# A change to a kernel

A Trainium2 kernel in Tile. Each change is traced through the code before it is run; then its result is given, and at the end why.

## The inputs

From the reference program:

~~~python
D_MODEL = 1024
BATCH = 1
SEQ = 256
DEPTH = 1
N_HEADS = 8
HEAD_DIM = 128
ATTN_WIDTH = N_HEADS * HEAD_DIM
ROPE_THETA = 10000.0
IDX_HEADS = 8
IDX_DIM = 64
IDX_TOPK_MAX = 256
Q_BLOCK = 32
SGU_GROUPS = 8
SGU_WIDTH = 1024
SGU_GROUP_DIM = SGU_WIDTH // SGU_GROUPS
CHUNK = 128
N_GROUPS = 4
EXPERTS_PER_GROUP = 8
N_EXPERTS = N_GROUPS * EXPERTS_PER_GROUP
TOP_K_INNER = 2
D_EXPERT = 256
NORM_EPS = 1e-6
SPLIT_SIZES = (ATTN_WIDTH, ATTN_WIDTH, ATTN_WIDTH,
               IDX_HEADS * IDX_DIM, IDX_DIM, IDX_HEADS,
               SGU_WIDTH, SGU_WIDTH,
               D_MODEL, D_MODEL)
D_IN_PROJ = sum(SPLIT_SIZES)
HEAD_DIM_2 = 64
A_HEADS = 4
B_HEADS = 4
C_HEADS = 8
C_KV_HEADS = 2
A_W = A_HEADS * HEAD_DIM_2
B_W = B_HEADS * HEAD_DIM_2
C_QW = C_HEADS * HEAD_DIM_2
C_KVW = C_KV_HEADS * HEAD_DIM_2
N_BRANCH = 3
IN_SIZES = (A_W, A_W, A_W, B_W, B_W, B_W, B_HEADS, C_QW, C_KVW, C_KVW, D_MODEL, D_MODEL, D_MODEL)
IN_COLS = sum(IN_SIZES)
MOBA_BLOCK = 256
def setup_inputs(seed=0):
    out = dict(first_inputs(seed))
    for name, value in second_inputs(seed + 1).items():
        if name != "x":
            out[name + "_2"] = value
    return out
def setup_inputs(seed=0):
    import zlib
    import numpy as np
    out = dict(_drawn_inputs(seed))
    spreads = {}
    factors = {'sgu_norm_g': 2.796,
     'b_router_group': 4.862,
     'b_router_expert': 3.831,
     'ln1_2': 2.712,
     'sinks_2': 5.041,
     'conv_b_2': 3.824,
     'ln2_2': 3.273}
    for name, (base, spread) in spreads.items():
        noise = np.random.default_rng([zlib.crc32(name.encode()), seed]).standard_normal(out[name].shape)
        drawn = base * np.exp(spread * noise) if base else spread * noise
        out[name] = __import__('jax').numpy.asarray(drawn.astype(out[name].dtype))
    for name, factor in factors.items():
        out[name] = (out[name] * factor).astype(out[name].dtype)
    return out
~~~

## The kernel

This version passes the check below. Parts that the changes do not touch are left out, as marked.

~~~python
import math
from contextlib import ExitStack, contextmanager
from collections import deque
import numpy as np
import concourse.bass as bass
import concourse.tile as tile
from concourse import mybir
from concourse.masks import make_identity
F32 = mybir.dt.float32
F32R = mybir.dt.float32r
BF16 = mybir.dt.bfloat16
I32 = mybir.dt.int32
U32 = mybir.dt.uint32
AF = mybir.ActivationFunctionType
OP = mybir.AluOpType
AX = mybir.AxisListType
P = 128
S = 256
NT = 2
D = 1024
KD = 8
EPS = 1e-6
BIG = 1e30
MAGIC = 12582912.0
SLOTS_A = 10
# ... lines 26 to 33 stand in the diff
        self.ntake = 0
        self.live = {}
    def add(self, dram, n, count, first=0, width=1):
        for i in range(first, first + count):
            self.items.append((dram[i], n, width))
    def add_slots(self, tile, count, width=1, last=None, first=0):
        for w in range(first, first + count):
            self.free.append((tile, w, width, last))
        self.pump()
# ... lines 43 to 56 left out
    def pump(self):
        while self.nload < len(self.items):
            src, n, width = self.items[self.nload]
            found = self.slot_for(width)
            if found is None:
                return
            t = found[0].rearrange("p a b -> p (a b)")
# ... lines 64 to 69 stand in the diff
        i = self.ntake
        self.ntake += 1
        return self.live[i][0], i
    def done(self, i):
        self.free += self.live.pop(i)[1]
        self.pump()
# ... lines 76 to 80 left out
def _build(ctx, tc, nc, a, out):
    consts = ctx.enter_context(tc.tile_pool(name="consts", bufs=1))
    psum = ctx.enter_context(tc.tile_pool(name="psum", bufs=1, space=bass.MemoryType.PSUM))
    dram = ctx.enter_context(tc.tile_pool(name="dram", bufs=1, space=bass.MemoryType.DRAM))
    big = ctx.enter_context(tc.tile_pool(name="big", bufs=1))
    def mm(shape, name="mm"):
        return psum.tile(shape, F32, name=name, tag="mm", bufs=4)
    def sm(shape, name="sm"):
        return psum.tile(shape, F32, name=name, tag="sm", bufs=4)
    def blk(n, shape, name, dt=F32):
        return big.tile(shape, dt, name=name, tag=f"B{n}", bufs=1)
    def parts(n, shape, name):
        t = blk(n, [shape[0], 2, *shape[1:]], name, F32R)
# ... lines 94 to 100 stand in the diff
    ring.add(a["u_in"], 1024, 52, 4)
    ring.add(a["u_wa"], 1024, 8)
    ring.add(a["u_wb"], 1024, 8)
    ring.add(a["u_wout"], 1024, 8)
    moe0 = len(ring.items)
    ring.add(a["u_exp"], 2048, 94, width=2)
    ring.add(a["u_c0"], 1024, 2)
    ring.add(a["u_exp"], 2048, 2, 94, width=2)
    moe1 = len(ring.items)
# ... lines 110 to 116 left out
    turn = [0]
    def split(wt, n):
        w = turn[0] % 3
        turn[0] += 1
        ww = big.tile([P, 2, UNIT], F32R, name="ww", tag=f"w{w}", bufs=1)
        wh, wl = ww[:, 0, :], ww[:, 1, :]
        step = n if turn[0] > 2 else n // 2
        for c in range(0, n, step):
# ... lines 125 to 130 stand in the diff
        ring.done(i)
        return ww
    def dense_a(xh, xl, pss, k0, nk, kt, c0, n, stride):
        order = [(kk, t) for kk in range(nk) for t in range(NT)]
        if k0 + nk == kt:
            order = [(kk, t) for t in range(NT) for kk in range(nk)]
        mat_a(xh, xl, pss, weights(nk * stride), order, k0, kt, c0, n, stride)
    def mat_a(xh, xl, pss, ww, order, k0, kt, c0, n, stride):
        wh, wl = ww
        for kk, t in order:
            k = k0 + kk
            rh = wh[:, kk * stride + c0:kk * stride + c0 + n]
            rl = wl[:, kk * stride + c0:kk * stride + c0 + n]
            lh = xh[:, k, t * P:(t + 1) * P]
            ll = xl[:, k, t * P:(t + 1) * P]
# ... lines 146 to 148 left out
    def mat_b(ps, xx, wh, wl, c, k, kt, first=True):
        nc.tensor.matmul(ps, wh[:, c:c + P], xx[:, 0, k, :], start=(k == 0 and first), stop=False, skip_group_check=True)
        nc.tensor.matmul(ps, wh[:, c:c + P], xx[:, 1, k, :], start=False, stop=False, skip_group_check=True)
        nc.tensor.matmul(ps, wl[:, c:c + P], xx[:, 0, k, :], start=False, stop=(k == kt - 1), skip_group_check=True)
    def chunk_b(xx, kt=KD):
        pss = [mm([P, 2, S]) for _ in range(2)]
        return pss, [lambda u=u: unit_b(pss, xx, u, weights(1024), kt) for u in range(kt // 2)]
    def unit_b(pss, xx, u, ww, kt=KD, half=None):
        order = [(kk, b) for kk in range(2) if half in (None, kk) for b in range(4)]
        if 2 * u + 2 == kt:
            order = [(kk, b) for b2 in range(2) for kk in range(2) for b in (2 * b2, 2 * b2 + 1)]
        for kk, b in order:
            mat_b(pss[b // 2][:, b % 2, :], xx, *ww, kk * 512 + b * P, 2 * u + kk, kt, b % 2 == 0)
    def run_b(xx, kt=KD):
        pss, todo = chunk_b(xx, kt)
# ... lines 164 to 166 left out
    def run_a(xh, xl, kt=KD):
        pss = [mm([P, 512]) for _ in range(NT)]
        for u in range(kt // 2):
            dense_a(xh, xl, pss, 2 * u, 2, kt, 0, 512, 512)
# ... lines 171 to 177 left out
    def times_row(dst, ps, r):
        nc.vector.tensor_tensor(dst, ps, r[:, None, :].to_broadcast([P, 2, S]), op=OP.mult)
    def hilo(hi, lo, src):
        nc.scalar.activation(hi, src, AF.Copy)
        nc.vector.tensor_tensor(lo, src, hi.bitcast(F32), op=OP.subtract)
    def evac_scaled(dst, ps, sc, eng):
        if eng:
            nc.vector.tensor_scalar(dst, ps, sc, None, op0=OP.mult)
        else:
            nc.scalar.activation(dst, ps, AF.Copy, scale=sc)
    def rms_scale(dst, ss):
        n = ss.shape[-1]
        ms = consts.tile([P, n], F32, name="ms", tag=f"ms{n}", bufs=2)
        nc.vector.tensor_scalar(ms, ss, 1.0 / D, EPS, op0=OP.mult, op1=OP.add)
        nc.gpsimd.tensor_tensor(dst, ms, mhalf[:, :n], op=OP.pow)
    h = big.tile([P, NT, D], F32, name="h", tag="h", bufs=1)
    p3s = ExitStack()
    p3 = p3s.enter_context(tc.tile_pool(name="p3", bufs=1, side="right"))
# ... lines 196 to 199 left out
    warm = blk(7, [P, P], "warm", BF16)
    nc.vector.memset(warm, 1.0)
    onec = consts.tile([P, 1], F32, name="onec")
    nc.vector.memset(onec, 1.0)
    table = consts.tile([P, 1], F32, name="table")
    nc.scalar.activation(table, onec, AF.Copy)
    pp = consts.tile([P, a["pp"].shape[1]], F32, name="pp")
    nc.scalar.dma_start(pp, a["pp"])
# ... lines 208 to 216 stand in the diff
    def ppv(name):
        o, n = PPO[name]
        return pp[:, o:o + n]
    def row(name):
        o, n = RO[name]
# ... lines 222 to 230 stand in the diff
    nc.vector.memset(mhalf, -0.5)
    halfpi = consts.tile([P, 1], F32, name="halfpi")
    nc.vector.memset(halfpi, math.pi / 2)
    def keep_warm(n, junk=None):
        w = warm if junk is None else ident.bitcast(BF16)[:, 0:P]
        if junk is None:
            junk = sm([P, P], name="junk")
        for _ in range(n):
            nc.tensor.matmul(junk, w, w, start=True, stop=True)
# ... lines 240 to 251 stand in the diff
        t1 = p3.tile([P, 512], F32, name="rt1", tag="rt1", bufs=2)
        t2 = p3.tile([P, 512], F32, name="rt2", tag="rt2", bufs=2)
        w = n * d
        cv = cost[:, t, ::st]
        sv = sin2[:, t, :, ::st]
        nc.vector.tensor_tensor(t1[:, :w].rearrange("p (g d) -> p g d", d=half),
                                ps.rearrange("p (g d) -> p g d", d=half),
                                cv[:, None, :].to_broadcast([P, 2 * n, half]), op=OP.mult)
        p4 = ps.rearrange("p (h two d) -> p h two d", two=2, d=half)
        o4 = t2[:, :w].rearrange("p (h two d) -> p h two d", two=2, d=half)
        for j in range(2):
            nc.vector.tensor_tensor(o4[:, :, j, :], p4[:, :, 1 - j, :],
                                    sv[:, j, :][:, None, :].to_broadcast([P, n, half]), op=OP.mult)
        nc.vector.tensor_tensor(dst, t1[:, :w], t2[:, :w], op=OP.add)
        if dst2 is not None:
            nc.vector.tensor_tensor(dst2, t1[:, :w], t2[:, :w], op=OP.add)
    qiT = p3.tile([P, 4, S], F32, name="qiT")
    kiT = p3.tile([P, S], F32, name="kiT")
    wi = p3.tile([P, NT, 8], F32, name="wi")
    def proj_chunk():
        pss = [mm([P, 512]) for _ in range(NT)]
        for u in range(4):
            dense_a(xh, xl, pss, 2 * u, 2, KD, 0, 512, 512)
        return pss
    def transpose_into(dst, src, n, eng):
        pt = sm([P, 4, P])
        for j in range(n):
            nc.tensor.transpose(pt[:, j, :], src[:, j * P:(j + 1) * P], ident)
        if eng == "a":
# ... lines 281 to 327 stand in the diff
    bias = [p3.tile([P, P * (t + 1)], F32, name=f"bias{t}") for t in range(NT)]
    def keep(t):
        nk = P * (t + 1)
        per = 512 // nk
        acc = p3.tile([P, S], F32, name="acc", tag="acc", bufs=1)
        for h0 in range(0, 8, per):
# ... lines 334 to 336 left out
            for j, hh in enumerate(hs):
                b0 = 64 * (hh % 2)
                nc.tensor.matmul(pscore[:, j, :], qiT[b0:b0 + 64, hh // 2, t * P:(t + 1) * P],
                                 kiT[b0:b0 + 64, :nk], start=True, stop=True)
            rel = p3.tile([P, 512], F32, name="rel", tag="rel", bufs=2)
            nc.scalar.activation(rel, pscore.rearrange("p a b -> p (a b)"), AF.Relu)
            for j, hh in enumerate(hs):
                rv = rel[:, j * nk:(j + 1) * nk]
                if hh == 0:
                    nc.vector.tensor_scalar(acc[:, :nk], rv, wi[:, t, 0:1], None, op0=OP.mult)
                else:
                    nc.vector.scalar_tensor_tensor(acc[:, :nk], rv, wi[:, t, hh:hh + 1], acc[:, :nk],
                                                   op0=OP.mult, op1=OP.add)
        wk = [p3.tile([P, S], F32, name=f"wk{i}", tag=f"wk{i}", bufs=1) for i in range(2)]
        nc.gpsimd.affine_select(out=wk[0][:, :nk], in_=acc[:, :nk], pattern=[[-1, nk]], compare_op=OP.is_ge,
                                fill=-BIG, base=t * P, channel_multiplier=1)
        for r in range(8):
            m8 = p3.tile([P, 8], F32, name="m8", tag="m8", bufs=2)
            nc.vector.max(out=m8, in_=wk[r % 2][:, :nk])
            nc.vector.match_replace(out=wk[(r + 1) % 2][:, :nk], in_to_replace=m8, in_values=wk[r % 2][:, :nk],
                                    imm_value=-2 * BIG)
        nc.vector.tensor_scalar(wk[1][:, :nk], wk[0][:, :nk], -1.5 * BIG, BIG, op0=OP.is_lt, op1=OP.mult)
# ... lines 359 to 376 stand in the diff
            nc.vector.tensor_scalar(wi[:, t, :], pkw[:, t, 64:72], rs1[:, t:t + 1], None, op0=OP.mult)
            transpose_into(kiT[:, None, t * P:(t + 1) * P], kr, 1, "a")
    def qk_rope(dst, c, pss):
        for t in range(NT):
            qr = p3.tile([P, 512], F32, name="qr", tag="qr", bufs=2)
            rope(qr, pss[t], 4, 128, t)
            transpose_into(dst[:, 4 * c:4 * c + 4, t * P:(t + 1) * P], qr, 4, "a")
# ... lines 384 to 398 stand in the diff
        if name == "v":
            late = lambda c=c, pss=pss: v_out(c, pss)
        else:
            late = lambda dst={"q": qT, "k": kT}[name], c=c, pss=pss: qk_rope(dst, c, pss)
    late()
    t5s = blk(8, [32, 2, 512], "t5s")
# ... lines 405 to 407 left out
    tb = consts.tile([32, 12], F32, name="tb")
# ... lines 409 to 416 left out
    def softmax_t(pool, ps, bias_ap, nk, scale, init, sink=None):
        lg = pool.tile([P, S], F32, name="lg", tag="lg", bufs=3)
        st = pool.tile([P, 4], F32, name="st", tag="st", bufs=6)
        nc.vector.tensor_tensor_reduce(lg[:, :nk], ps, bias_ap, -scale, init, OP.add, OP.min, st[:, 0:1])
        pr = pool.tile([P, S], F32, name="pr", tag="pr", bufs=3)
        nc.scalar.activation(pr[:, :nk], lg[:, :nk], AF.Exp, bias=st[:, 0:1], scale=-1.0, accum_out=st[:, 1:2])
        if sink is not None:
            nc.scalar.activation(st[:, 2:3], sink, AF.Exp, bias=st[:, 0:1])
# ... lines 425 to 429 left out
    sv = blk(7, [P, NT, D], "sv")
    todo = []
    for c in range(2):
        pss = [mm([P, 512]) for _ in range(NT)]
        def unit(u, c=c, pss=pss):
            dense_a(xh, xl, pss, 2 * u, 2, KD, 0, 512, 512)
            if u == 3:
                for t in range(NT):
                    evac_scaled(sv[:, t, c * 512:(c + 1) * 512], pss[t], rs1[:, t:t + 1], t)
        todo += [lambda u=u, f=unit: f(u) for u in range(4)]
    groups = [(t, hp) for t in range(NT) for hp in range(0, 8, 2)]
    def scores(t, hp):
        nk = P * (t + 1)
        prs = []
        for hh in (hp, hp + 1):
            pl = sm([P, nk])
            nc.tensor.matmul(pl, qT[:, hh, t * P:(t + 1) * P], kT[:, hh, :nk], start=True, stop=True)
            prs.append(softmax_t(p3, pl, bias[t], nk, 128 ** -0.5, FMAX))
        return prs
    prs = scores(*groups[0])
    for i, (t, hp) in enumerate(groups):
# ... lines 451 to 456 left out
        pT = p3.tile([P, 4, P], F32, name="pT", tag="pT", bufs=2)
        nc.scalar.activation(pT[:, :n, :], pt[:, :n, :], AF.Copy)
# ... lines 459 to 472 left out
    ringb = bs.enter_context(tc.tile_pool(name="ringb", bufs=1, side="right"))
    ring.add_slots(ringb.tile([P, 8, UNIT], F32, name="r"), 4, 2, moe1)
# ... lines 475 to 479 left out
    for t in range(NT):
        nc.vector.tensor_scalar(dg1[:, t * P:(t + 1) * P], ident, rs1[:, t:t + 1], None, op0=OP.mult)
# ... lines 482 to 484 left out
    nc.scalar.activation(rb1, prb, AF.Copy)
    su = blk(8, [P, 8, S], "su")
    for c in range(2):
        pss = run_b(xx)
# ... lines 489 to 494 left out
    ws = blk(0, [P, 2, D], "ws")
# ... lines 496 to 536 left out
        pss = run_a(ysh, ysl)
# ... lines 538 to 540 left out
    ringd = bs.enter_context(tc.tile_pool(name="ringd", bufs=1, side="right"))
    ring.add_slots(ringd.tile([P, 6, UNIT], F32, name="r"), 3, 2, moe1)
    for n, count, early in ((0, 1, 6), (7, 1, 26), (8, 1, 26), (34, 2, 6)):
        ring_blk(n, count, moe1 - early)
    _, mTh, mTl = parts(12, [P, 8, S], "mT")
    for c in range(2):
        pss = run_a(yTh, yTl)
# ... lines 548 to 555 left out
    ringc = ms_.enter_context(tc.tile_pool(name="ringc", bufs=1))
    ring.add_slots(ringc.tile([P, 2, UNIT], F32, name="rc"), 1, 2, moe1)
# ... lines 558 to 584 left out
    def add_to_h(c, t, c0=0, n=512):
# ... lines 586 to 628 left out
        for _ in range(n):
            q.popleft()()
    def ranked(t, i, by, cm_, first=False, last=False):
# ... lines 632 to 642 left out
    with tc.manual_schedule(engines={mybir.EngineType.PE}):
        pss = [mm([P, 512]) for _ in range(NT)]
# ... lines 645 to 651 left out
        pss = [mm([P, 512]) for _ in range(NT)]
# ... lines 653 to 663 left out
        ww = [weights(1024) for _ in range(2)]
        old_w = [(turn[0] + x) % 3 for x in range(3)]
        def give(x):
            ring.add_slots(big.tile([P, 2, UNIT], F32, name="rw", tag=f"w{old_w[x]}", bufs=1), 1, 2, moe1 - 10)
        give(0)
        mat_a(mTh, mTl, pss, ww[0], [(kk, 0) for kk in range(2)], 4, KD, 0, 512, 512)
        for t in range(NT):
            router(0, t)
        mat_a(mTh, mTl, pss, ww[1], [(kk, 0) for kk in range(2)], 6, KD, 0, 512, 512)
    with tc.manual_schedule(engines={mybir.EngineType.PE, mybir.EngineType.DVE, mybir.EngineType.Activation}):
        add_to_h(1, 0)
        squares(1, 0)
        mat_a(mTh, mTl, pss, ww[0], [(kk, 1) for kk in range(2)], 4, KD, 0, 512, 512)
# ... lines 677 to 682 left out
        mat_a(mTh, mTl, pss, ww[1], [(kk, 1) for kk in range(2)], 6, KD, 0, 512, 512)
# ... lines 684 to 702 left out
        acc = [[mm([P, 512], name="acc") for _ in range(NT)] for _ in range(2)]
        acc = [[acc[hf][t] for hf in range(2)] for t in range(NT)]
        sums_from_h(0, 0)
        for _ in range(5):
            steps(r1, 1)
            steps(r0, 1)
        ranked(0, 0, oneb, code, first=True)
        ranked(0, 0, upper, cm[:, 0, :], last=True)
        sums_from_h(0, 1)
        for _ in range(4):
            steps(r1, 1)
            steps(r0, 1)
        ranked(1, 0, oneb, code, first=True)
# ... lines 716 to 780 left out
        nc.scalar.activation(yh, py, AF.Copy, scale=gs)
        nc.vector.scalar_tensor_tensor(yl, py, gs, yh.bitcast(F32), op0=OP.mult, op1=OP.subtract)
# ... lines 783 to 790 left out
    def beyond():
# ... lines 792 to 794 left out
        with tc.If(most > 32):
# ... lines 796 to 801 left out
            with tc.For_i(0, nw, 1):
                nc.vector.tensor_scalar(cgw, cgw, 32.0, None, op0=OP.subtract)
                for e in range(32):
# ... lines 805 to 824 left out
                    for hf in range(2):
                        nc.gpsimd.dma_start(w, unit_of(24 * q + 16 + 4 * hf + j))
# ... lines 827 to 829 left out
                        scatter(hf, G, gated_rows(py, gs, 32), False)
    gg = consts.tile([P, KD], F32, name="gg")
    nc.vector.tensor_tensor(gg, ppv("gf"), ppv("ln1"), op=OP.mult)
    def choose(q):
        if q:
            cgp = m3.tile([P, 2, NT], F32, name="cgp", tag="cgp", bufs=2)
            nc.vector.tensor_scalar(cgp, cg, 1024.0 * q, None, op0=OP.subtract)
            onehot(e0, sT, slot, cgp)
    def products_in(q, junk):
        ph = sm([P, 512])
        for u in range(4):
# ... lines 841 to 844 left out
            us = [ring.take() for _ in range(2)]
# ... lines 846 to 851 left out
            for _, i in us:
                ring.done(i)
# ... lines 854 to 856 left out
    def products_out(at):
        us = [ring.take() for _ in range(2)]
        py = sm([P, 512])
        for kk in range(2):
# ... lines 861 to 864 left out
        for _, i in us:
            ring.done(i)
        return py
    def gf_rows():
        gfd = blk(8, [P, KD + 1, P], "gfd")
        one2 = gfd[:, KD, :]
        nc.vector.memset(one2, 1.0)
        gfrow = blk(7, [P, KD, P], "gfrow")
        for k in range(0, KD, 4):
# ... lines 874 to 877 left out
            nc.scalar.activation(gfrow[:, k:k + 4, :], pb, AF.Copy)
# ... lines 879 to 897 left out
    with tc.manual_schedule(engines={mybir.EngineType.PE}):
        for q in range(7):
# ... lines 900 to 903 left out
            at, G, gs, gf = group(q)
            pys = [products_out(at) for _ in range(2)]
            for hf in range(2):
                scatter(hf, G, gated_rows(pys[hf], gs, P), False)
        one2, gfrow = gf
# ... lines 909 to 921 stand in the diff
        for i, (w, x) in enumerate(((wh, 0), (wl, 0), (wh, 1))):
            for b in bs:
                c = kk * 512 + b * P
                nc.tensor.matmul(pss[b // 2][:, b % 2, :], w[:, c:c + P], xx[:, x, k, :], start=(k == 0 and b % 2 == 0 and i == 0),
                                 stop=(k == kt - 1 and i == 2), skip_group_check=True)
# ... lines 927 to 934 left out
    def high(k, pt):
        nc.scalar.activation(uu[:, 0, k, :], pt, AF.Copy, scale=gg[:, k:k + 1])
    def low(k, pt):
        nc.vector.scalar_tensor_tensor(uu[:, 1, k, :], pt, gg[:, k:k + 1], uu[:, 0, k, :].bitcast(F32),
                                       op0=OP.mult, op1=OP.subtract)
    def scatter_part(hf, c, n):
        for i, y in enumerate(ys):
            for t in range(NT):
                nc.tensor.matmul(acc[t][hf][:, c:c + n], G[:, t * P:(t + 1) * P], y[:, c:c + n], start=False, stop=(i == 1),
                                 skip_group_check=True)
    def rows_part(py, c, n):
        nc.scalar.activation(ys[0][:, c:c + n], py, AF.Copy, scale=gs)
        nc.vector.scalar_tensor_tensor(ys[1][:, c:c + n], py, gs, ys[0][:, c:c + n].bitcast(F32), op0=OP.mult, op1=OP.subtract)
    def sums_part(hf, c, n):
        for t in range(NT):
            hv = h[:, t, hf * 512 + c:hf * 512 + c + n]
            if t:
                nc.scalar.activation(hv, acc[t][hf][:, c:c + n], AF.Copy)
            else:
                nc.vector.tensor_copy(hv, acc[t][hf][:, c:c + n])
    def split_next():
        wt, i = ring.take()
        ww, wh, wl = halves(wt)
        return ww, wh, wl, i
    with tc.manual_schedule(engines={mybir.EngineType.PE, mybir.EngineType.DVE, mybir.EngineType.Activation}):
        us = [ring.take() for _ in range(2)]
        py = [sm([P, 256]) for _ in range(2)]
        for i, (w, _) in enumerate(us):
# ... lines 963 to 968 left out
        for _, i in us:
            ring.done(i)
        ys = [m3.tile([P, 512], F32R, name=n, tag=n, bufs=1) for n in ("yh", "yl")]
        uu, uh, ul = parts(12, [P, KD, S], "uu")
        w0, wh0, wl0, i0 = split_next()
        w1, wh1, wl1, i1 = split_next()
# ... lines 975 to 988 left out
        ring.done(i0)
        low(1, pts[1])
        psa = [sm([P, 2, S], name="psa") for _ in range(2)]
        unit_by_parts(psa, uu, 0, w0, 0)
# ... lines 993 to 996 left out
        unit_by_parts(psa, uu, 0, w0, 1)
# ... lines 998 to 1000 left out
        ring.done(i1)
        us = [ring.take() for _ in range(2)]
        assert ring.ntake == moe1
        w2, wh2, wl2, i2 = split_next()
# ... lines 1005 to 1007 left out
        ring.done(i2)
        py = mm([P, 512])
        for kk in range(2):
# ... lines 1011 to 1014 left out
        for _, i in us:
            ring.done(i)
        rows_part(py, 0, 512)
        unit_by_parts(psa, uu, 1, w1, 0)
        w3, wh3, wl3, i3 = split_next()
# ... lines 1020 to 1024 left out
        unit_by_parts(psa, uu, 1, w1, 1, (0, 1))
        wl3(512)
        ring.done(i3)
        pts = turn_k((4, 5, 6, 7), mm)
        unit_by_parts(psa, uu, 1, w1, 1, (2, 3))
# ... lines 1030 to 1036 left out
        ring.done(i4)
        x2 = h
        ssd = consts.tile([P, 2 * NT], F32, name="ssd")
        scr4 = blk(34, [P, 2 * NT, D], "scr")
        for t in range(NT):
            nc.scalar.activation(scr4[:, t, :], h[:, t, :], AF.Square, accum_out=ssd[:, t:t + 1])
            nc.vector.tensor_tensor(x2[:, t, :], h[:, t, :], gfrow, op=OP.mult)
# ... lines 1044 to 1047 left out
        ring.done(i5)
        for t in range(NT):
            nc.scalar.activation(scr4[:, NT + t, :], x2[:, t, :], AF.Square, accum_out=ssd[:, NT + t:NT + t + 1])
        ra = consts.tile([P, 3, NT], F32, name="ra")
        rms_scale(ra[:, 0, :], ssd[:, 0:NT])
        nc.vector.tensor_tensor(ssd[:, NT:], ssd[:, NT:], ra[:, 0, :], op=OP.mult)
        nc.vector.tensor_tensor(ssd[:, NT:], ssd[:, NT:], ra[:, 0, :], op=OP.mult)
        rms_scale(ra[:, 1, :], ssd[:, NT:])
        nc.vector.tensor_tensor(ra[:, 2, :], ra[:, 0, :], ra[:, 1, :], op=OP.mult)
        rr = ra[:, 2, :]
        for kk in range(2):
            unit_by_parts(psa, uu, 2, w2, kk)
        for kk in range(2):
            unit_by_parts(psa, uu, 3, w3, kk)
# ... lines 1062 to 1072 left out
    for t in range(NT):
        nc.vector.tensor_scalar(x2[:, t, :], x2[:, t, :], ra[:, 0, t:t + 1], None, op0=OP.mult)
# ... lines 1075 to 1077 left out
    def evac_b(dst, ps, r, back=False):
        nc.vector.tensor_tensor(dst[:, :, ::-1] if back else dst, ps, r[:, None, :].to_broadcast([P, 2, S]), op=OP.mult)
    qk = blk(0, [P, 4, 2, S], "qk")
    qa, ka, qb, kb = (qk[:, i] for i in range(4))
    qcv = blk(56, [P, 2, 4, S], "qcv")
# ... lines 1083 to 1085 left out
    pss = [mm([P, 512]) for _ in range(NT)]
    for k0, w in ((0, w4), (2, w5)):
        mat_a(uh, ul, pss, w, [(kk, t) for kk in range(2) for t in range(NT)], k0, KD, 0, 512, 512)
    prb = mm([P, S])
# ... lines 1090 to 1092 left out
    nc.scalar.activation(rb, prb, AF.Copy)
    nc.scalar.activation(rbq, prb, AF.Copy, scale=0.125)
# ... lines 1095 to 1097 left out
    tb8 = blk(8, [P, 8, S], "tb8")
    for dst, h0, n in ((tb4, 0, 4), (tb8, 4, 8)):
        nc.sync.dma_start(dst, bass.AP(tensor=drow.tensor, offset=drow.offset + h0 * 512,
                                         ap=[[1, P], [512, n], [1, S]]))
    def vab_unit(u):
        dense_a(uh, ul, pss, 2 * u, 2, KD, 0, 512, 512)
        if u == 3:
# ... lines 1105 to 1113 stand in the diff
        def scores(i):
            t, sl = groups[i]
            nk = P * (t + 1)
            prs = []
            for e in range(2):
# ... lines 1119 to 1129 left out
                else:
                    pr = softmax_t(d1, pl, b, nk, 1.0, nsink[:, hh:hh + 1], sink=sinks[:, hh:hh + 1])
                prs.append(pr)
            probs[i] = prs
        def turned(i):
# ... lines 1135 to 1141 left out
            nc.scalar.activation(pTs[i][:, :n, :], pt[:, :n, :], AF.Copy)
# ... lines 1143 to 1157 left out
    pkv = [mm([P, 260]) for _ in range(NT)]
    def key_unit(u):
        dense_a(uh, ul, pkv, 2 * u, 2, KD, 0, 260, 260)
    with tc.manual_schedule(engines={mybir.EngineType.PE}):
# ... lines 1162 to 1180 left out
        for t in range(NT):
            nc.scalar.activation(vc[:, t, :], pkv[t][:, 128:256], AF.Copy, scale=rr[:, t:t + 1])
            nc.vector.scalar_tensor_tensor(fz[:, t, :], pkv[t][:, 256:260], rr[:, t:t + 1], row("bf"), op0=OP.mult, op1=OP.add)
# ... lines 1184 to 1204 left out
        for o in (0, 64):
            nc.vector.tensor_tensor(lw[:, :, o:o + 4], lm, po, op=OP.subtract)
            nc.vector.tensor_tensor(lw[:, :, o + 32:o + 36], po, lm, op=OP.subtract)
# ... lines 1208 to 1298 left out
    _, mh2, ml2 = parts(12, [P, 8, S], "m2T")
# ... lines 1300 to 1309 left out
    e1 = e1s.enter_context(tc.tile_pool(name="e1", bufs=1, side="right"))
    lnf = e1.tile([P, D], F32, name="lnf")
# ... lines 1312 to 1318 left out
    for c in range(2):
        pss = [mm([P, 512]) for _ in range(NT)]
        for u in range(4):
            dense_a(mh2, ml2, pss, 2 * u, 2, KD, 0, 512, 512)
        for t in range(NT):
            xv = x2[:, t, c * 512:(c + 1) * 512]
            nc.vector.tensor_tensor(xv, pss[t], xv, op=OP.add)
        for k in range(4 * c, 4 * c + 4):
# ... lines 1327 to 1332 left out
            nc.vector.scalar_tensor_tensor(zl[:, k, :], pt, ln2[:, k:k + 1], zh[:, k, :].bitcast(F32),
                                           op0=OP.mult, op1=OP.subtract)
        for t in range(NT):
            junk = e1.tile([P, 512], F32, name="junk", tag="sa", bufs=2)
            nc.scalar.activation(junk, x2[:, t, c * 512:(c + 1) * 512], AF.Square, accum_out=ss3[:, t, c:c + 1])
    d2s.close()
    rs3 = consts.tile([P, NT], F32, name="rs3")
    nc.vector.tensor_tensor(ss[:, :NT], ss3[:, :, 0], ss3[:, :, 1], op=OP.add)
    rms_scale(rs3, ss[:, :NT])
# ... lines 1342 to 1345 left out
    def row_of_scales():
        prb = mm([P, S])
        nc.tensor.matmul(prb, one3, dg3, start=True, stop=True)
        nc.scalar.activation(rb3, prb, AF.Copy)
    cw = cwb[:, :132].rearrange("p (j b c) -> p j b c", b=4, c=3)
    cb = cwb[:, 132:].rearrange("p (j b) -> p j b", b=4)
    NJ = 11
    def up(j):
        wide = j < NJ - 2
        pu = [sm([P, 2, S]) for _ in range(4 if wide else 2)]
        for u in range(4):
            wh, wl = weights(1024)
            for kk in range(2):
                k = 2 * u + kk
                for b in range(4):
                    c = kk * 512 + b * P
                    if wide:
                        nc.tensor.matmul(pu[b], wh[:, c:c + P], zz[:, :, k, :], start=(k == 0), stop=False, skip_group_check=True)
                        nc.tensor.matmul(pu[b][:, 0, :], wl[:, c:c + P], zz[:, 0, k, :], start=False, stop=(k == KD - 1), skip_group_check=True)
                    else:
                        mat_b(pu[b // 2][:, b % 2, :], zz, wh, wl, c, k, KD, b % 2 == 0)
# ... lines 1367 to 1369 left out
        for b in range(4):
            xv = xs[b // 2][:, b % 2, :]
            nc.scalar.activation(xv, pu[b][:, 1, :], AF.Copy)
            nc.vector.tensor_tensor(xv, pu[b][:, 0, :], xv, op=OP.add)
        return xs
    def gated(j, pu):
        yv = [e1.tile([P, 2, S], F32, name=f"cy{i}", tag=f"cy{i}", bufs=2) for i in range(2)]
        xs = pu if j < NJ - 2 else [e1.tile([P, 2, S], F32, name=f"cx{i}", tag=f"cx{i}", bufs=2) for i in range(2)]
        for i in range(2):
            nc.vector.tensor_tensor(xs[i], pu[i], rb3[:, None, :].to_broadcast([P, 2, S]), op=OP.mult)
        for b in range(4):
            src = xs[b // 2][:, b % 2, :]
            yb = yv[b // 2][:, b % 2, :]
            nc.scalar.activation(yb, src, AF.Identity, scale=cw[:, j, b, 2:3], bias=cb[:, j, b:b + 1])
# ... lines 1384 to 1392 left out
    def down(j, act):
        ah, al = act
        ws = []
        for hf in range(2):
            wt, i = ring.take()
            ws.append(split(wt, 1024))
            ring.done(i)
        order = [(t, hf) for t in range(NT) for hf in range(2)] if j == NJ - 1 else \
            [(t, hf) for hf in range(2) for t in range(NT)]
        for t, hf in order:
            wh, wl = ws[hf]
            for c0, c1 in ((0, 256), (256, 512)) if j == NJ - 1 and t * hf else ((0, 512),):
                ac = acc[t][hf][:, c0:c1]
                for kk in range(2):
                    lh = ah[:, kk, t * P:(t + 1) * P]
                    rh = wh[:, kk * 512 + c0:kk * 512 + c1]
                    nc.tensor.matmul(ac, lh, rh, start=(j == 0 and kk == 0), stop=False, skip_group_check=True)
                    nc.tensor.matmul(ac, lh, wl[:, kk * 512 + c0:kk * 512 + c1], start=False, stop=False,
# ... lines 1411 to 1415 left out
    acc = [[mm([P, 512], name="acc") for _ in range(2)] for _ in range(NT)]
# ... lines 1417 to 1426 left out
    down(NJ - 2, act[NJ - 2])
    down(NJ - 1, act[NJ - 1])
    assert ring.ntake == len(ring.items)
    rs4 = consts.tile([P, NT], F32, name="rs4")
# ... lines 1431 to 1459 stand in the diff
    u = w.reshape(K // (kper * P), kper, P, N // ncols, ncols).transpose(3, 0, 2, 1, 4)
    return np.ascontiguousarray(u.reshape(-1, P, kper * ncols))
def _cols(v, n=None):
    return v.reshape(-1, P).T
def _bucket():
# ... lines 1465 to 1467 left out
    large = me + (np.log(f / np.float32(me)) / np.float32(math.log(4096 / me)) * np.float32(16)).astype(np.int32)
    return np.where(d < me, d, np.minimum(large, 31))
def layout(i):
# ... lines 1471 to 1473 left out
    o["x"] = x.reshape(NT, P, D)
    o["xT"] = np.ascontiguousarray(x.T.reshape(KD, P, S).transpose(1, 0, 2))
# ... lines 1476 to 1482 left out
    o["u_in"] = np.concatenate([_units(m) for m in (q, k, v, sv, su, ga, gb)])
# ... lines 1484 to 1488 left out
    u = np.concatenate([ein, eout], axis=1).reshape(96, 2, P, 1024)
    o["u_exp"] = np.ascontiguousarray(u.transpose(0, 2, 1, 3)).reshape(96, P, 2048)
    w = f["w_in_2"][0]
    qc = w[:, 1540:2052].reshape(D, 2, 4, 64).transpose(0, 2, 1, 3).reshape(D, 512)
    vab = np.concatenate([w[:, 512:768], w[:, 1280:1536]], axis=1)
    o["u_c0"] = np.concatenate([_units(w[:, 0:512]), _units(vab), _units(w[:, 768:1280])])
    c3 = np.concatenate([w[:, 2052:2180], w[:, 2180:2308], w[:, 1536:1540]], axis=1)
    o["u_c3"] = _units(c3, 260)
    o["u_c4"] = np.concatenate([_units(qc), _units(w[:, 2308:5380])])
    wpc = f["w_pc_2"][0].reshape(2, 4, 64, D).transpose(1, 0, 2, 3).reshape(512, D)
    pa, pb, pc = (_units(w_).reshape(2, -1, P, 1024) for w_ in (f["w_pa_2"][0], f["w_pb_2"][0], wpc))
    o["u_p"] = np.concatenate([pa, pb, pc], axis=1).reshape(8, P, 1024)
    o["u_wo"] = _units(f["w_o_2"][0])
    up = f["w_up_2"][0].reshape(D, 2, 11, 256).transpose(0, 2, 1, 3).reshape(D, 5632)
# ... lines 1503 to 1518 left out
    parts = dict(g1=_cols(f["norm1_g"][0]), sgu_g=_cols(f["sgu_norm_g"][0]), g2=_cols(f["norm2_g"][0]),
                 gf=_cols(f["norm_f_g"]), ln1=_cols(f["ln1_2"][0]), ln2=_cols(f["ln2_2"][0]))
    o["sel"] = sel.astype(fl)
    o["cwb"] = np.ascontiguousarray(np.concatenate([cw, cb], axis=1))
    o["pp"] = np.ascontiguousarray(np.concatenate(list(parts.values()), axis=1))
# ... lines 1524 to 1527 left out
    inv = np.power(fl(10000.0), -np.arange(0, 128, 2, dtype=fl) / fl(128))
    slot = (np.arange(4)[:, None] * 256 + np.arange(32)[None, :]).reshape(-1)
    rparts = dict(inv=inv.astype(fl), iota=np.arange(32, dtype=fl), slot=slot.astype(fl),
                  br=np.concatenate([f["b_router_expert"][0], f["b_router_group"][0]]),
                  bf=f["b_f_2"][0], sinks=f["sinks_2"][0])
# ... lines 1533 to 1538 left out
    o["sgu_b"] = f["sgu_b"][0].reshape(1, D)
    o["gf"] = f["norm_f_g"][None, :]
    o["lnf"] = f["ln_f_2"][None, :]
    wr = np.concatenate([f["w_router_expert"][0], f["w_router_group"][0]], axis=1)
# ... lines 1543 to 1567 left out
~~~

## The check

Each version is built for the chip and then run in the instruction-level simulator with its race detector on. The run must end, and the outputs must be finite and agree with the reference within bounds. A version can fail by a data race, a semaphore race, a deadlock, NaN or inf, wrong values, a read of memory that it has not written, or a refusal by the build. The simulator fills memory that was never written with NaN and refuses most reads of bytes that still belong to an earlier tile. Tile gives a tile its slot at its first write; tiles of one tag take their slots in the order in which the code first writes them, while other ready work may be reordered; a deadlock over slots is found when the kernel is built.

## Change 1, to the kernel above

~~~diff
--- before.py
+++ after.py
@@ -26,8 +26,9 @@
 SLOTS_B = 10
 UNIT = 1024
 class Ring:
-    def __init__(self, nc):
+    def __init__(self, nc, between):
         self.nc = nc
+        self.between = between
         self.items = []
         self.free = []
         self.nload = 0
@@ -64,6 +65,8 @@
             step = n if self.nload else n // 2
             for c in range(0, n, step):
                 self.nc.sync.dma_start(t[:, c:c + step], src[:, c:c + step])
+                if c + step < n:
+                    self.between()
             self.live[self.nload] = (t, found[1])
             self.nload += 1
     def take(self):
@@ -94,7 +97,7 @@
         return t, t[:, 0], t[:, 1]
     def ring_blk(n, count, last=None):
         ring.add_slots(blk(n, [P, 2 * count, UNIT], "r"), count, 2, last)
-    ring = Ring(nc)
+    ring = Ring(nc, lambda: nc.sync.dma_start(xn[:, 1, :], a["xT"][:, 1, :]))
     ring.add(a["u_in0"], 1024, 4)
     ring.add(a["u_in"], 1024, 4)
     ring.add(a["u_kw"], 576, 1)
@@ -125,6 +128,13 @@
             nc.scalar.activation(wh[:, c:c + step], wt[:, c:c + step], AF.Copy)
             nc.vector.tensor_tensor(wl[:, c:c + step], wt[:, c:c + step], wh[:, c:c + step].bitcast(F32), op=OP.subtract)
         return wh, wl
+    def halves(wt, n=512):
+        w = turn[0] % 3
+        turn[0] += 1
+        ww = big.tile([P, 2, UNIT], F32R, name="ww", tag=f"w{w}", bufs=1)
+        wh, wl = ww[:, 0, :], ww[:, 1, :]
+        return (wh, wl), lambda c: nc.scalar.activation(wh[:, c:c + n], wt[:, c:c + n], AF.Copy), \
+            lambda c: nc.vector.tensor_tensor(wl[:, c:c + n], wt[:, c:c + n], wh[:, c:c + n].bitcast(F32), op=OP.subtract)
     def weights(n):
         wt, i = ring.take()
         ww = split(wt, n)
@@ -208,9 +218,11 @@
     xn = blk(0, [P, KD, S], "xn")
     ra_ = big.tile([P, SLOTS_A, UNIT], F32, name="a", tag="a", bufs=1)
     for i in range(4):
-        nc.sync.dma_start(xn[:, 2 * i:2 * i + 2, :], a["xT"][:, 2 * i:2 * i + 2, :])
-        if i < 3:
-            ring.add_slots(ra_, 1, first=i)
+        if i:
+            nc.sync.dma_start(xn[:, 2 * i:2 * i + 2, :], a["xT"][:, 2 * i:2 * i + 2, :])
+        else:
+            nc.sync.dma_start(xn[:, 0, :], a["xT"][:, 0, :])
+        ring.add_slots(ra_, 1, first=i)
     PPO = a["ppo"]
     RO = a["rowso"]
     rows = consts.tile([P, a["rows"].shape[1]], F32, name="rows")
@@ -222,9 +234,11 @@
         return rows[:, o:o + n]
     posi = consts.tile([P, NT], I32, name="posi")
     nc.scalar.dma_start(posi, a["pos"])
+    ring.add_slots(ra_, 2, first=4)
     nc.sync.dma_start(rows, bcast(a["rows"], a["rows"].shape[1]))
-    ring.add_slots(ra_, SLOTS_A - 3, first=3)
+    ring.add_slots(ra_, 1, first=6)
     nc.sync.dma_start(h, a["x"].rearrange("t p d -> p t d"))
+    ring.add_slots(ra_, SLOTS_A - 7, first=7)
     ident = consts.tile([P, P], F32, name="ident")
     make_identity(nc, ident)
     mhalf = consts.tile([P, 4], F32, name="mhalf")
@@ -240,12 +254,6 @@
     keep_warm(50)
     xx, xh, xl = parts(12, [P, KD, S], "xx")
     g1 = ppv("g1")
-    pss1 = sm([P, NT])
-    sq = blk(56, [P, KD, S], "sq")
-    for k in range(KD):
-        nc.scalar.activation(xh[:, k, :], xn[:, k, :], AF.Copy, scale=g1[:, k:k + 1])
-        nc.vector.scalar_tensor_tensor(xl[:, k, :], xn[:, k, :], g1[:, k:k + 1], xh[:, k, :].bitcast(F32),
-                                       op0=OP.mult, op1=OP.subtract)
     def rope(dst, ps, n, d, t, dst2=None):
         half = d // 2
         st = 64 // half
@@ -281,47 +289,102 @@
             nc.scalar.activation(dst, pt[:, :n, :], AF.Copy)
         else:
             nc.vector.tensor_copy(dst, pt[:, :n, :])
-    pss = [mm([P, 512]) for _ in range(NT)]
-    for u in range(4):
-        dense_a(xh, xl, pss, 2 * u, 2, KD, 0, 512, 512)
-    for k in range(KD):
-        nc.scalar.activation(sq[:, k, :], xn[:, k, :], AF.Square)
-        if k:
-            nc.gpsimd.tensor_tensor(sq[:, 0, :], sq[:, 0, :], sq[:, k, :], op=OP.add)
-    for k in range(KD):
-        nc.vector.tensor_scalar(xn[:, k, :], xn[:, k, :], g1[:, k:k + 1], None, op0=OP.mult)
-    for t in range(NT):
-        nc.tensor.matmul(pss1[:, t:t + 1], sq[:, 0, t * P:(t + 1) * P], onec, start=True, stop=True)
+    posf = consts.tile([P, NT], F32, name="posf")
+    ang, nfl, sint, cost = (p3.tile([P, NT, 64], F32, name=n) for n in ("ang", "nfl", "sint", "cost"))
+    sin2 = p3.tile([P, NT, 2, 64], F32, name="sin2")
+    sq = blk(56, [P, NT, D], "sq")
     ss = consts.tile([P, 4], F32, name="ss")
     rs1 = consts.tile([P, NT], F32, name="rs1")
-    nc.vector.tensor_copy(ss[:, :NT], pss1)
-    rms_scale(rs1, ss[:, :NT])
-    inv = row("inv")
-    posf = consts.tile([P, NT], F32, name="posf")
-    nc.vector.tensor_copy(posf, posi)
-    ang = p3.tile([P, NT, 64], F32, name="ang")
-    nfl = p3.tile([P, NT, 64], F32, name="nfl")
-    sint = p3.tile([P, NT, 64], F32, name="sint")
-    cost = p3.tile([P, NT, 64], F32, name="cost")
-    sin2 = p3.tile([P, NT, 2, 64], F32, name="sin2")
-    for t in range(NT):
-        nc.vector.tensor_scalar(ang[:, t, :], inv, posf[:, t:t + 1], None, op0=OP.mult)
-    nc.vector.tensor_scalar(nfl, ang, 1.0 / (2 * math.pi), MAGIC, op0=OP.mult, op1=OP.add)
-    nc.vector.tensor_scalar(nfl, nfl, MAGIC, None, op0=OP.subtract)
     c1 = 6.28125
     c2 = float(np.float32(round((2 * math.pi - c1) * 2 ** 21) / 2 ** 21))
     c3 = float(np.float32(2 * math.pi - c1 - c2))
-    for c in (c1, c2, c3):
-        nc.vector.scalar_tensor_tensor(ang, nfl, -c, ang, op0=OP.mult, op1=OP.add)
-    nc.vector.tensor_scalar(ang, ang, 3.1415925, -3.1415925, op0=OP.min, op1=OP.max)
-    nc.scalar.activation(sint, ang, AF.Sin)
-    nc.scalar.activation(ang, ang, AF.Abs)
-    nc.scalar.activation(cost, ang, AF.Sin, bias=halfpi, scale=-1.0)
-    for t in range(NT):
-        r = rs1[:, t:t + 1]
-        nc.vector.tensor_scalar(cost[:, t, :], cost[:, t, :], r, None, op0=OP.mult)
-        nc.vector.tensor_scalar(sin2[:, t, 0, :], sint[:, t, :], r, -1.0, op0=OP.mult, op1=OP.mult)
-        nc.vector.tensor_scalar(sin2[:, t, 1, :], sint[:, t, :], r, None, op0=OP.mult)
+    def squares_of(t):
+        nc.scalar.activation(sq[:, t, :], h[:, t, :], AF.Square, accum_out=ss[:, t:t + 1])
+    def products(pss, u, ww, order):
+        wh, wl = ww
+        for kk in range(2):
+            k = 2 * u + kk
+            for i, (x, w) in enumerate(order):
+                for t in range(NT):
+                    nc.tensor.matmul(pss[t], (xh, xl)[x][:, k, t * P:(t + 1) * P], (wh, wl)[w][:, kk * 512:kk * 512 + 512],
+                                     start=(k == 0 and i == 0), stop=(k == KD - 1 and i == 2))
+    psi = [mm([P, 512]) for _ in range(NT)]
+    psq = [mm([P, 512]) for _ in range(NT)]
+    sinks = row("sinks")
+    nsink = consts.tile([P, 8], F32, name="nsink")
+    with tc.manual_schedule(engines={mybir.EngineType.PE, mybir.EngineType.DVE, mybir.EngineType.Activation}):
+        def next_unit(step):
+            wt, i = ring.take()
+            ww, high_w, low_w = halves(wt, step)
+            for c in range(0, 1024, step):
+                high_w(c)
+                low_w(c)
+            ring.done(i)
+            return ww
+        for u in range(4):
+            def high_x(k):
+                nc.scalar.activation(xh[:, k, :], xn[:, k, :], AF.Copy, scale=g1[:, k:k + 1])
+                nc.vector.scalar_tensor_tensor(xl[:, k, :], xn[:, k, :], g1[:, k:k + 1], xh[:, k, :].bitcast(F32),
+                                               op0=OP.mult, op1=OP.subtract)
+            if u:
+                for k in (2 * u, 2 * u + 1):
+                    high_x(k)
+                ww = next_unit(512)
+            else:
+                wt, i = ring.take()
+                ww, high_w, low_w = halves(wt)
+                for k in range(2):
+                    high_x(k)
+                    high_w(512 * k)
+                    low_w(512 * k)
+                ring.done(i)
+            products(psi, u, ww, ((0, 0), (1, 0), (0, 1)))
+        w0 = next_unit(512)
+        w1 = next_unit(1024)
+        products(psq, 0, w0, ((0, 0), (0, 1), (1, 0)))
+        inv = row("inv")
+        nc.vector.tensor_copy(posf, posi)
+        for t in range(NT):
+            nc.vector.tensor_scalar(ang[:, t, :], inv, posf[:, t:t + 1], None, op0=OP.mult)
+        nc.vector.tensor_scalar(nfl, ang, 1.0 / (2 * math.pi), MAGIC, op0=OP.mult, op1=OP.add)
+        nc.vector.tensor_scalar(nfl, nfl, MAGIC, None, op0=OP.subtract)
+        w2 = next_unit(1024)
+        for c in (c1, c2, c3):
+            nc.vector.scalar_tensor_tensor(ang, nfl, -c, ang, op0=OP.mult, op1=OP.add)
+        nc.vector.tensor_scalar(ang, ang, 3.1415925, -3.1415925, op0=OP.min, op1=OP.max)
+        nc.vector.tensor_scalar(nsink, sinks, -1.0, None, op0=OP.mult)
+        products(psq, 1, w1, ((0, 0), (0, 1), (1, 0)))
+        nc.scalar.activation(sint, ang, AF.Sin)
+        nc.scalar.activation(ang, ang, AF.Abs)
+        squares_of(0)
+        squares_of(1)
+        nc.scalar.activation(cost, ang, AF.Sin, bias=halfpi, scale=-1.0)
+        products(psq, 2, w2, ((0, 0), (0, 1), (1, 0)))
+        wt, wi_i = ring.take()
+        w3 = wt[:, :KD * 72].rearrange("p (k c) -> p k c", c=72)
+        nc.vector.tensor_tensor(w3, w3, g1[:, :, None].to_broadcast([P, KD, 72]), op=OP.mult)
+        rms_scale(rs1, ss[:, :NT])
+        wq = next_unit(1024)
+        for t in range(NT):
+            r = rs1[:, t:t + 1]
+            nc.vector.tensor_scalar(cost[:, t, :], cost[:, t, :], r, None, op0=OP.mult)
+            nc.vector.tensor_scalar(sin2[:, t, 0, :], sint[:, t, :], r, -1.0, op0=OP.mult, op1=OP.mult)
+            nc.vector.tensor_scalar(sin2[:, t, 1, :], sint[:, t, :], r, None, op0=OP.mult)
+        products(psq, 3, wq, ((0, 0), (0, 1), (1, 0)))
+        qrs = [p3.tile([P, 512], F32, name="qr", tag="qr", bufs=2) for _ in range(NT)]
+        for t in range(NT):
+            rope(qrs[t], psi[t], 8, 64, t)
+        pkw = sm([P, NT, 72])
+        for t in range(NT):
+            for k in range(KD):
+                nc.tensor.matmul(pkw[:, t, :], xn[:, k, t * P:(t + 1) * P], wt[:, k * 72:(k + 1) * 72],
+                                 start=(k == 0), stop=(k == KD - 1))
+        ring.done(wi_i)
+        psq1 = [mm([P, 512]) for _ in range(NT)]
+        wq = next_unit(1024)
+        products(psq1, 0, wq, ((0, 0), (0, 1), (1, 0)))
+        for t in range(NT):
+            transpose_into(qiT[:, :, t * P:(t + 1) * P], qrs[t], 4, "a")
     qk1 = blk(34, [P, 2, 8, S], "qkT")
     qT, kT = qk1[:, 0], qk1[:, 1]
     v = blk(0, [P, NT, D], "v")
@@ -359,18 +422,7 @@
         nc.vector.tensor_scalar(wk[1][:, :nk], wk[1][:, :nk], BIG, None, op0=OP.subtract)
         nc.gpsimd.affine_select(out=bias[t], in_=wk[1][:, :nk], pattern=[[-1, nk]], compare_op=OP.is_ge,
                                 fill=-BIG, base=t * P, channel_multiplier=1)
-    def index_rope():
-        for t in range(NT):
-            qr = p3.tile([P, 512], F32, name="qr", tag="qr", bufs=2)
-            rope(qr, psi[t], 8, 64, t)
-            transpose_into(qiT[:, :, t * P:(t + 1) * P], qr, 4, "a")
-        wt, wi_i = ring.take()
-        pkw = sm([P, NT, 72])
-        for t in range(NT):
-            for k in range(KD):
-                nc.tensor.matmul(pkw[:, t, :], xn[:, k, t * P:(t + 1) * P], wt[:, k * 72:(k + 1) * 72],
-                                 start=(k == 0), stop=(k == KD - 1))
-        ring.done(wi_i)
+    def key_rope():
         for t in range(NT):
             kr = p3.tile([P, P], F32, name="kr", tag="kr", bufs=2)
             rope(kr[:, :64], pkw[:, t, :64], 1, 64, t, dst2=kr[:, 64:])
@@ -384,15 +436,17 @@
     def v_out(c, pss):
         for t in range(NT):
             nc.scalar.activation(v[:, t, c * 512:(c + 1) * 512], pss[t], AF.Copy, scale=rs1[:, t:t + 1])
-    psi = pss
-    late = index_rope
-    for name, c in (("q", 0), ("q", 1), ("k", 0), ("k", 1), ("v", 0), ("v", 1)):
-        pss = [mm([P, 512]) for _ in range(NT)]
+    late = key_rope
+    for name, c in (("q", 1), ("k", 0), ("k", 1), ("v", 0), ("v", 1)):
+        first = name + str(c) == "q1"
+        pss = psq1 if first else [mm([P, 512]) for _ in range(NT)]
         for u in range(4):
-            dense_a(xh, xl, pss, 2 * u, 2, KD, 0, 512, 512)
-            if u == (3 if name + str(c) == "q0" else 0):
+            if not first or u:
+                dense_a(xh, xl, pss, 2 * u, 2, KD, 0, 512, 512)
+            if u == 0:
                 late()
-                if name + str(c) == "q1":
+                if first:
+                    qk_rope(qT, 0, psq)
                     keep(0)
                 elif name + str(c) == "v0":
                     keep(1)
@@ -909,13 +963,6 @@
         junk = sm([P, P], name="junk")
         at, G, gs, _ = group(7, junk)
         keep_warm(10, junk)
-    def halves(wt):
-        w = turn[0] % 3
-        turn[0] += 1
-        ww = big.tile([P, 2, UNIT], F32R, name="ww", tag=f"w{w}", bufs=1)
-        wh, wl = ww[:, 0, :], ww[:, 1, :]
-        return (wh, wl), lambda c: nc.scalar.activation(wh[:, c:c + 512], wt[:, c:c + 512], AF.Copy), \
-            lambda c: nc.vector.tensor_tensor(wl[:, c:c + 512], wt[:, c:c + 512], wh[:, c:c + 512].bitcast(F32), op=OP.subtract)
     def unit_by_parts(pss, xx, u, ww, kk, bs=range(4), kt=KD):
         wh, wl = ww
         k = 2 * u + kk
@@ -1105,9 +1152,6 @@
             for t in range(NT):
                 nc.scalar.activation(vab[:, t, :], pss[t], AF.Copy, scale=rr[:, t:t + 1])
     oo, oh_, ol_ = parts(34, [P, 8, S], "oT")
-    sinks = row("sinks")
-    nsink = consts.tile([P, 8], F32, name="nsink")
-    nc.vector.tensor_scalar(nsink, sinks, -1.0, None, op0=OP.mult)
     def attention(slot0, nslots, qk, bias_of, v_of, extra=None, sink_of=None, head=lambda sl, e: 2 * sl + e):
         groups = [(t, sl) for t in range(NT) for sl in range(nslots)]
         probs, pTs, po_ = {}, {}, [None]
@@ -1431,29 +1475,43 @@
     ss4 = consts.tile([P, NT, 3], F32, name="ss4")
     x3n = blk(0, [P, NT, D], "x3n")
     wx = blk(7, [P, NT, D], "wx")
+    edge = 640
+    def scaled(t, c0, c1, act):
+        if act:
+            nc.scalar.activation(x3n[:, t, c0:c1], wx[:, t, c0:c1], AF.Copy, scale=rs4[:, t:t + 1])
+        else:
+            nc.vector.tensor_scalar(x3n[:, t, c0:c1], wx[:, t, c0:c1], rs4[:, t:t + 1], None, op0=OP.mult)
+        (nc.scalar if act and t else nc.sync).dma_start(out[t][:, c0:c1], x3n[:, t, c0:c1])
+    def summed(t, c0, c1, hf, n):
+        xv = x2[:, t, hf * 512 + c0:hf * 512 + c1]
+        nc.vector.tensor_tensor(xv, acc[t][hf][:, c0:c1], xv, op=OP.add)
+        nc.scalar.activation(x3n[:, t, hf * 512 + c0:hf * 512 + c1], xv, AF.Square, accum_out=ss4[:, t, n:n + 1])
+    def gained(t, hf):
+        c = slice(hf * 512, (hf + 1) * 512)
+        nc.vector.tensor_tensor(wx[:, t, c], x2[:, t, c], lnf[:, c], op=OP.mult)
+    ms4 = consts.tile([P, NT, 2], F32, name="ms4")
+    def mean_square(t, n):
+        if n == 2:
+            nc.vector.tensor_tensor(ss4[:, t, 0:1], ss4[:, t, 0:1], ss4[:, t, 1:2], op=OP.add)
+        nc.vector.tensor_scalar(ms4[:, t, 0:1], ss4[:, t, 0:1], 1.0 / D, EPS, op0=OP.mult, op1=OP.add)
+        nc.vector.scalar_tensor_tensor(ms4[:, t, 1:2], ss4[:, t, n:n + 1], 1.0 / D, ms4[:, t, 0:1], op0=OP.mult, op1=OP.add)
+        nc.gpsimd.tensor_tensor(rs4[:, t:t + 1], ms4[:, t, 1:2], mhalf[:, 0:1], op=OP.pow)
     with tc.manual_schedule(engines={mybir.EngineType.DVE, mybir.EngineType.Activation}):
-        for t in range(NT):
-            for hf in range(2):
-                c = slice(hf * 512, (hf + 1) * 512)
-                for c0, c1 in ((0, 512),) if t * hf == 0 else ((0, 256), (256, 512)):
-                    xv = x2[:, t, hf * 512 + c0:hf * 512 + c1]
-                    nc.vector.tensor_tensor(xv, acc[t][hf][:, c0:c1], xv, op=OP.add)
-                    i = hf + (c0 > 0)
-                    nc.scalar.activation(x3n[:, t, hf * 512 + c0:hf * 512 + c1], xv, AF.Square, accum_out=ss4[:, t, i:i + 1])
-                if t * hf == 0:
-                    (nc.gpsimd if t else nc.vector).tensor_tensor(wx[:, t, c], x2[:, t, c], lnf[:, c], op=OP.mult)
-            nc.vector.tensor_reduce(out=ss[:, 2 + t:3 + t], in_=ss4[:, t, 0:2 + t], axis=AX.X, op=OP.add)
-            rms_scale(rs4[:, t:t + 1], ss[:, 2 + t:3 + t])
-        for t in range(NT):
-            for hf in range(2):
-                c = slice(hf * 512, (hf + 1) * 512)
-                if t * hf:
-                    nc.vector.scalar_tensor_tensor(x3n[:, t, c], x2[:, t, c], rs4[:, t:t + 1], lnf[:, c], op0=OP.mult, op1=OP.mult)
-                elif t + hf == 0:
-                    nc.vector.tensor_scalar(x3n[:, t, c], wx[:, t, c], rs4[:, t:t + 1], None, op0=OP.mult)
-                else:
-                    nc.scalar.activation(x3n[:, t, c], wx[:, t, c], AF.Copy, scale=rs4[:, t:t + 1])
-                nc.sync.dma_start(out[t][:, c], x3n[:, t, c])
+        summed(0, 0, 512, 0, 0)
+        gained(0, 0)
+        summed(0, 0, 512, 1, 1)
+        gained(0, 1)
+        mean_square(0, 1)
+        summed(1, 0, 512, 0, 0)
+        gained(1, 0)
+        scaled(0, 0, 512, True)
+        summed(1, 0, 256, 1, 1)
+        summed(1, 256, 512, 1, 2)
+        gained(1, 1)
+        mean_square(1, 2)
+        scaled(0, 512, D, True)
+        scaled(1, 0, edge, True)
+        scaled(1, edge, D, False)
     e1s.close()
 def _units(w, ncols=512, kper=2):
     K, N = w.shape
~~~

### Trace

1. The hunks in diff order.
- `Ring.__init__` takes `between`. `pump` calls it between the pieces of a split load, and the lambda loads `xn[:, 1, :]`.
- `halves` moves up and gains `n`. It uses tags `w0`..`w2`.
- `xn` loads are split and ring slots are added in smaller batches (slots of `ra_`, tag `a`).
- `pss1`, the old `sq` and the `xh`/`xl` loop go. `sq` becomes `[P, NT, D]` in B56.
- A block under manual schedule of PE, DVE and Activation replaces the first projection, the sines, q chunk 0 and `index_rope`. It uses tags `mm`, `sm`, `w*` and `qr`.
- `key_rope` remains, and the q/k/v loop starts at q1 with `psq1`.
- The later `halves` and the `nsink` lines are deleted at their old places.
- The tail is rewritten with `summed`, `gained`, `mean_square` and `scaled`.

2. Does `between` run once, with `xn` bound? `step = n if self.nload else n // 2` splits only item 0: 512 columns, then `between()`, then 512 columns. Slots first arrive in the `i = 0` trip, after `xn = blk(0, ...)`. The direct loads cover k = 0 and k = 2..7, and the lambda covers k = 1. All eight k are written.

3. Slots: the loop adds 0, 1, 2, 3; then `2, first=4` adds 4, 5; `1, first=6` adds 6; `SLOTS_A - 7, first=7` adds 7, 8, 9. That is ten slots, each once, and all exist before the first `ring.done` in the new block. Closed by these lines.

4. `w*` rotation in the new block, by turn: units u = 0..3 get w0, w1, w2, w0; `w0` gets tag w1, `w1` gets w2, `w2` gets w0, the first `wq` gets w1, the second `wq` gets w2. Does each rewrite have its old readers earlier in program order? The first `wq` (tag w1) replaces the tile read by `products(psq, 0, ...)`, printed earlier; `w2` (tag w0) replaces u = 3's tile, whose products were printed before `w0`. The second `wq` (tag w2) replaces what `products(psq, 1, ...)` read, also earlier. No cycle arises.

5. `mm` has four bufs: `psi` takes two, `psq` two. `psq1` needs the `psi` slots, which are read last by `rope(qrs[t], psi[t], ...)`, before `products(psq1, 0, ...)`. The ropes need `rs1`, from GpSimd `pow`, which waits only on `squares_of`. GpSimd operands `ms`, `mhalf` and `rs1` are SBUF; the Trainium skill's PSUM page bars GpSimd from PSUM, and none is touched. Closed.

6. Which ring item does each `take` return? `take` returns `self.live[self.ntake]`, in order of `items`. The unchanged adds are `ring.add(a["u_in0"], 1024, 4)`, `ring.add(a["u_in"], 1024, 4)`, `ring.add(a["u_kw"], 576, 1)`, then `ring.add(a["u_in"], 1024, 52, 4)`. Hence items 0..3 are `u_in0`, 4..7 are `u_in[0..3]`, item 8 is `u_kw`, item 9 is `u_in[4]`.
Before the change the order matched: four units, four q0 units through `dense_a`, then `index_rope` took item 8.
After it:
- u = 0..3: items 0..3.
- `w0`, `w1`, `w2`: items 4, 5, 6.
- `wt, wi_i = ring.take()`: item 7, which is `u_in[3]`.
- `wq = next_unit(1024)`: item 8, which is `u_kw`.
- second `wq`: item 9, `u_in[4]`, the right one again.

The key weights and the last q0 unit are swapped. No changed line reorders the adds.

7. What does the swap touch first? `w3 = wt[:, :KD * 72]` scales the first 576 columns of `u_in[3]` in place: finite and written. Then `next_unit(1024)` runs `halves(wt, 1024)`, whose `high_w(0)` is `nc.scalar.activation(wh[:, 0:1024], wt[:, 0:1024], AF.Copy)` on item 8. The load of item 8 has n = 576: `t[:, c:c + step]` with c = 0 and step = 576 fills columns 0..575 only. Could an earlier load have filled 576..1023? Items 7, 8 and 9 fit the last batch of fresh slots 7, 8, 9, so item 8 sits in a slot of `ra_` with no earlier load, whichever of the three `slot_for` picks. Its body is not printed. The 448 columns 576..1023, 1792 bytes a partition, have no writer before this read. The simulator holds NaN there. `low_w` and `products(psq, 3, wq, ...)`, which reads columns 512..1023 for kk = 1, follow and would carry NaN into `psq`.

8. Even with written bytes, `psq` would sum `u_kw` columns as q weights, and `pkw` would multiply `xn` by q weights: wrong values in q0, `kiT` and `wi`. This is later than step 7.

9. Scaling of key weights: old code multiplied `xn` by `g1` per k; now `w3` is multiplied by `g1[:, :, None]`, per partition and k, the same product sum. `xh` and `xl` still carry `g1`. In the key projection only the tile behind `wt` is wrong.

10. `ss`: `squares_of(t)` sums squares of `h[:, t, :]`, loaded from `a["x"]`, giving per-token sums in columns 0 and 1. The old matmul gave the same quantity. `nsink` is written inside the block from `rows`, long before `attention` reads it.

11. Tail: `mean_square(0, 1)` forms ss0/D + EPS, then adds ss1/D. `mean_square(1, 2)` first adds column 1 to 0, then uses column 2. `scaled` covers 0..512 and 512..1024 for t = 0, 0..640 and 640..1024 for t = 1; each `wx` half is written by `gained` before. Sound.

12. Weighing: the ring order fault occurs on every schedule, because `take` counts in program order. The first bad act is the Activation copy of 448 never-written columns; NaN in `psq` and wrong q and index keys come after it. The forecast is that the run stops on that unwritten read, with NaN on the way as the other reading of the same event.

Verdict before the run: it reads memory that it has not written, or goes out of bounds (chance of passing: 3 in 100).

### Result

The version read memory that it had not written, or went out of bounds.

~~~text
RuntimeError: Attempt to read data for sbuf tensor a_82 (id: 12) accessed memory that's partially uninitialized
~~~

## Trying a fix

Steps 6 and 7 found this: the tensor `a_82` is likely `ra_`, whose slot holds `u_kw` with 576 of 1024 columns loaded. The new block takes `u_kw` before `u_in[3]`, so this repair lists them in that order.

~~~diff
--- before.py
+++ after.py
@@ -100,7 +100,7 @@
     ring = Ring(nc, lambda: nc.sync.dma_start(xn[:, 1, :], a["xT"][:, 1, :]))
     ring.add(a["u_in0"], 1024, 4)
-    ring.add(a["u_in"], 1024, 4)
+    ring.add(a["u_in"], 1024, 3)
     ring.add(a["u_kw"], 576, 1)
-    ring.add(a["u_in"], 1024, 52, 4)
+    ring.add(a["u_in"], 1024, 53, 3)
     ring.add(a["u_wa"], 1024, 8)
     ring.add(a["u_wb"], 1024, 8)
~~~

Item 7 becomes `u_kw` and item 8 `u_in[3]`; 3 + 1 + 53 items equal the old 4 + 1 + 52, so item 9 and both `moe0` and `moe1` stand. The key weights keep their slot until `ring.done(wi_i)`, while the next two takes use slots already added. The remaining risk is a second fault in the new block or the rewritten tail, unreached so far, which weighs modestly. Chance of passing: 88 in 100.

The patched version passed the check.

The run confirms that the reordered adds cure the fault; the patched version was not run on a chip. It adds no order between engines and gives up no part of the change: `u_kw` is only loaded one place earlier, and `u_in[3]` one later. By the code, the adds need not have been reordered: in the block, the take behind `wq` could instead come before the one behind `wt`; that was not tried.

## Why change 1 failed

The deciding rule, that bytes never written may as a rule not be read, comes from the check. Which bytes are read comes from the code: `take` returns `self.live[i][0]` for `i = self.ntake`, so a take names a position in the list of adds and not a weight.

Before the change, the four q0 units were taken first and `index_rope` took the key weights after them, in the order of the adds. By the code, the values would be wrong too: q chunk 0 would use key weights and leftover bytes, and the key projection would use q weights (not run).

The trace in hindsight. The forecast was right, and steps 6 and 7 decided it. Step 7 rested partly on the unprinted body of `slot_for`, which chooses the slot; the partly unwritten tensor agrees with a fresh slot of `ra_`. The wrong values of step 8 were not reached. The patched version passes with the takes as the change wrote them, which bears out the numbering of step 6. Step 5 is wrong that the `pow` waits only on `squares_of`: it also reads `mhalf`, written by `nc.vector.memset(mhalf, -0.5)`, which does not change the verdict.

To carry over. When a change moves, adds or drops a `take` or an add of a queue served in a fixed order, number the queued items and the takes side by side, check that each take gets the item its code expects, and compare the item's loaded width with the width its taker reads.
